# Regrouping of the gate-B and FoX-projection products, with Winograd operand forms built per contraction half and started earlier

A Trainium2 kernel in Tile, reviewed for correctness before it was run.

## The reference

~~~python
import jax, jax.numpy as jnp
from jax import lax
import numpy as np
D_MODEL = 1024
BATCH = 1
SEQ = 512
DEPTH = 1
GDN_HEADS = 8
GDN_DK = 128
GDN_DV = 128
GDN_CONV = 4
GDN_CHUNK = 64
FOX_HEADS = 8
FOX_DH = 128
FOX_BLOCK = 128
D_FF = 4 * D_MODEL
EPS = 1e-6
GDN_QK_W = GDN_HEADS * GDN_DK
GDN_V_W = GDN_HEADS * GDN_DV
FOX_W = FOX_HEADS * FOX_DH
IN_SPLITS = (GDN_QK_W, GDN_QK_W, GDN_V_W, GDN_V_W, GDN_HEADS, GDN_HEADS,
             FOX_W, FOX_W, FOX_W, FOX_HEADS, D_MODEL, D_MODEL)
N_IN = sum(IN_SPLITS)
kernel_name = "hybrid_gdn_fox_gated_merge_block"
def rmsnorm(x, g):
    xf = x.astype(jnp.float32)
    y = xf * lax.rsqrt(jnp.mean(xf * xf, axis=-1, keepdims=True) + EPS)
    return (y * g.astype(jnp.float32)).astype(x.dtype)
def l2norm(x):
    xf = x.astype(jnp.float32)
    return xf * lax.rsqrt(jnp.sum(xf * xf, axis=-1, keepdims=True) + EPS)
def to_heads(x, n_heads):
    b, t, w = x.shape
    return x.reshape(b, t, n_heads, w // n_heads).transpose(0, 2, 1, 3)
def causal_depthwise_conv(x, w):
    k_width = w.shape[0]
    t = x.shape[1]
    xp = jnp.pad(x, ((0, 0), (k_width - 1, 0), (0, 0)))
    y = xp[:, 0:t] * w[0]
    for i in range(1, k_width):
        y = y + xp[:, i:i + t] * w[i]
    return y
def gated_delta_rule_chunked(q, k, v, g, beta):
    b, h, t, dk = q.shape
    dv = v.shape[-1]
    c = GDN_CHUNK
    n = t // c
    q = q.reshape(b, h, n, c, dk)
    k = k.reshape(b, h, n, c, dk)
    v = v.reshape(b, h, n, c, dv)
    g = g.reshape(b, h, n, c)
    beta = beta.reshape(b, h, n, c)
    G = jnp.cumsum(g, axis=-1)
    diff = G[..., :, None] - G[..., None, :]
    tri_incl = jnp.tril(jnp.ones((c, c), dtype=bool))
    tri_strict = jnp.tril(jnp.ones((c, c), dtype=bool), -1)
    decay = jnp.where(tri_incl, jnp.exp(jnp.where(tri_incl, diff, 0.0)), 0.0)
    kk = jnp.einsum('bhncd,bhnsd->bhncs', k, k)
    a_mat = jnp.where(tri_strict, beta[..., None] * kk * decay, 0.0)
    eye = jnp.eye(c, dtype=jnp.float32)
    rhs = jnp.concatenate([v * beta[..., None], k * (beta * jnp.exp(G))[..., None]], axis=-1)
    a_full = jnp.broadcast_to(a_mat + eye, (b, h, n, c, c))
    sol = lax.linalg.triangular_solve(a_full, rhs, left_side=True, lower=True,
                                      unit_diagonal=True)
    value, k_cum = sol[..., :dv], sol[..., dv:]
    attn_intra = jnp.einsum('bhncd,bhnsd->bhncs', q, k) * decay
    q_dec = q * jnp.exp(G)[..., None]
    g_last = G[..., -1:]
    k_dec = k * jnp.exp(g_last - G)[..., None]
    chunk_decay = jnp.exp(g_last[..., 0])
    def step(s, inp):
        value_c, kcum_c, attn_c, qdec_c, kdec_c, dec_c = inp
        v_new = value_c - jnp.einsum('bhcd,bhde->bhce', kcum_c, s)
        o = (jnp.einsum('bhcd,bhde->bhce', qdec_c, s)
             + jnp.einsum('bhcs,bhse->bhce', attn_c, v_new))
        s = s * dec_c[..., None, None] + jnp.einsum('bhcd,bhce->bhde', kdec_c, v_new)
        return s, o
    xs = tuple(jnp.moveaxis(a, 2, 0) for a in (value, k_cum, attn_intra, q_dec, k_dec, chunk_decay))
    s0 = jnp.zeros((b, h, dk, dv), jnp.float32)
    _, o = lax.scan(step, s0, xs)
    return jnp.moveaxis(o, 0, 2).reshape(b, h, t, dv)
def forgetting_attention(q, k, v, log_f):
    t = q.shape[2]
    cum = jnp.cumsum(log_f, axis=-1)
    scale = FOX_DH ** -0.5
    outs = []
    for i in range(t // FOX_BLOCK):
        q0 = i * FOX_BLOCK
        q1 = q0 + FOX_BLOCK
        s = (jnp.einsum('bhqd,bhkd->bhqk', q[:, :, q0:q1], k[:, :, :q1]) * scale
             + cum[:, :, q0:q1, None] - cum[:, :, None, :q1])
        mask = (q0 + jnp.arange(FOX_BLOCK))[:, None] >= jnp.arange(q1)[None, :]
        p = jax.nn.softmax(jnp.where(mask, s, -jnp.inf), axis=-1)
        outs.append(jnp.einsum('bhqk,bhkd->bhqd', p, v[:, :, :q1]))
    return jnp.concatenate(outs, axis=2)
def setup_inputs(seed: int = 0) -> dict:
    key = jax.random.key(seed)
    ks = jax.random.split(key, 20)
    f32 = jnp.float32
    def nrm(k, shape, fan_in):
        return jax.random.normal(k, shape, f32) * (fan_in ** -0.5)
    def gain(k, shape):
        return 1.0 + 0.02 * jax.random.normal(k, shape, f32)
    dt = jnp.exp(jax.random.uniform(ks[5], (DEPTH, GDN_HEADS), f32,
                                    minval=float(np.log(1e-3)), maxval=float(np.log(1e-1))))
    return {
        "x": jax.random.normal(ks[0], (BATCH, SEQ, D_MODEL), f32),
        "norm_mix_g": gain(ks[1], (DEPTH, D_MODEL)),
        "w_in": nrm(ks[2], (DEPTH, D_MODEL, N_IN), D_MODEL),
        "gdn_conv_w": nrm(ks[3], (DEPTH, GDN_CONV, 2 * GDN_QK_W + GDN_V_W), GDN_CONV),
        "gdn_a_log": jnp.log(jax.random.uniform(ks[4], (DEPTH, GDN_HEADS), f32, minval=1.0, maxval=16.0)),
        "gdn_dt_bias": dt + jnp.log(-jnp.expm1(-dt)),
        "gdn_norm_g": gain(ks[6], (DEPTH, GDN_DV)),
        "fox_q_norm_g": gain(ks[7], (DEPTH, FOX_DH)),
        "fox_k_norm_g": gain(ks[8], (DEPTH, FOX_DH)),
        "fox_f_bias": jax.random.uniform(ks[9], (DEPTH, FOX_HEADS), f32, minval=2.0, maxval=6.0),
        "w_proj_gdn": nrm(ks[10], (DEPTH, GDN_V_W, D_MODEL), GDN_V_W),
        "w_proj_fox": nrm(ks[11], (DEPTH, FOX_W, D_MODEL), FOX_W),
        "w_out": nrm(ks[12], (DEPTH, D_MODEL, D_MODEL), D_MODEL),
        "norm_mlp_g": gain(ks[13], (DEPTH, D_MODEL)),
        "w_up": nrm(ks[14], (DEPTH, D_MODEL, D_FF), D_MODEL),
        "w_down": nrm(ks[15], (DEPTH, D_FF, D_MODEL), D_FF),
    }
def reference(x, norm_mix_g, w_in, gdn_conv_w, gdn_a_log, gdn_dt_bias, gdn_norm_g,
              fox_q_norm_g, fox_k_norm_g, fox_f_bias, w_proj_gdn, w_proj_fox, w_out,
              norm_mlp_g, w_up, w_down):
    f32 = jnp.float32
    b, t, _ = x.shape
    split_idx = [int(i) for i in np.cumsum(IN_SPLITS)[:-1]]
    for l in range(DEPTH):
        u = rmsnorm(x, norm_mix_g[l])
        proj = u @ w_in[l]
        (gq, gk, gv, gz, ga, gb, fq, fk, fv, ff, gate_a, gate_b) = jnp.split(proj, split_idx, axis=-1)
        qkv = jax.nn.silu(causal_depthwise_conv(jnp.concatenate([gq, gk, gv], axis=-1), gdn_conv_w[l]))
        cq, ck, cv = jnp.split(qkv, [GDN_QK_W, 2 * GDN_QK_W], axis=-1)
        qh = l2norm(to_heads(cq, GDN_HEADS)) * (GDN_DK ** -0.5)
        kh = l2norm(to_heads(ck, GDN_HEADS))
        vh = to_heads(cv, GDN_HEADS).astype(f32)
        beta = jax.nn.sigmoid(gb.astype(f32)).transpose(0, 2, 1)
        g = (-jnp.exp(gdn_a_log[l].astype(f32))
             * jax.nn.softplus(ga.astype(f32) + gdn_dt_bias[l].astype(f32))).transpose(0, 2, 1)
        o_a = gated_delta_rule_chunked(qh, kh, vh, g, beta).transpose(0, 2, 1, 3)
        z = gz.reshape(b, t, GDN_HEADS, GDN_DV).astype(f32)
        o_a = rmsnorm(o_a, gdn_norm_g[l]) * jax.nn.silu(z)
        y_a = o_a.reshape(b, t, GDN_V_W).astype(x.dtype) @ w_proj_gdn[l]
        fqh = rmsnorm(to_heads(fq, FOX_HEADS), fox_q_norm_g[l]).astype(f32)
        fkh = rmsnorm(to_heads(fk, FOX_HEADS), fox_k_norm_g[l]).astype(f32)
        fvh = to_heads(fv, FOX_HEADS).astype(f32)
        log_f = jax.nn.log_sigmoid(ff.astype(f32) + fox_f_bias[l].astype(f32)).transpose(0, 2, 1)
        o_b = forgetting_attention(fqh, fkh, fvh, log_f).transpose(0, 2, 1, 3)
        y_b = o_b.reshape(b, t, FOX_W).astype(x.dtype) @ w_proj_fox[l]
        merged = jax.nn.sigmoid(gate_a) * y_a + jax.nn.sigmoid(gate_b) * y_b
        h = x + merged @ w_out[l]
        hn = rmsnorm(h, norm_mlp_g[l])
        x = h + jnp.square(jax.nn.relu(hn @ w_up[l])) @ w_down[l]
    return x
_drawn_inputs = setup_inputs
def setup_inputs(seed=0):
    import zlib
    import numpy as np
    out = dict(_drawn_inputs(seed))
    spreads = {}
    factors = {'norm_mix_g': 4.378,
     'gdn_norm_g': 8.0,
     'fox_q_norm_g': 8.0,
     'fox_k_norm_g': 8.0,
     'norm_mlp_g': 12.158}
    for name, (base, spread) in spreads.items():
        noise = np.random.default_rng([zlib.crc32(name.encode()), seed]).standard_normal(out[name].shape)
        drawn = base * np.exp(spread * noise) if base else spread * noise
        out[name] = __import__('jax').numpy.asarray(drawn.astype(out[name].dtype))
    for name, factor in factors.items():
        out[name] = (out[name] * factor).astype(out[name].dtype)
    return out
~~~

## The kernel before

This version passed the check below.

Parts that the change does not touch are left out, as marked.

~~~python
from contextlib import ExitStack
import concourse.bass as bass
import concourse.tile as tile
from concourse import mybir
from concourse.masks import (make_causal_mask, make_identity,
                             make_lower_triangular, make_upper_triangular)
F32 = mybir.dt.float32
F32R = mybir.dt.float32r
AF = mybir.ActivationFunctionType
ALU = mybir.AluOpType
AX = mybir.AxisListType
PSUM = bass.MemoryType.PSUM
DRAM = bass.MemoryType.DRAM
P = 128
T = 512
D = 1024
KT = D // P
H = 8
NCH = T // P
EPS = 1e-6
NPG = 50
NACC = 12
NMM = 3
NZX = 5
DC = 2
NWARM = 10
NZ1 = 5
LA_NEW = 6
LA_RAW = 3
LA_SPLIT = 2
INV_STEP = 2500
def hybrid_block(tc, a, out):
    nc = tc.nc
    ctx = ExitStack()
    cp = ctx.enter_context(tc.tile_pool(name="cp", bufs=1))
    pgp = ctx.enter_context(tc.tile_pool(name="pgp", bufs=NPG))
    wraw = ctx.enter_context(tc.tile_pool(name="wraw", bufs=3))
    whl = ctx.enter_context(tc.tile_pool(name="whl", bufs=4))
    smp = ctx.enter_context(tc.tile_pool(name="smp", bufs=8))
    drp = ctx.enter_context(tc.tile_pool(name="drp", bufs=1, space=DRAM))
    mix = ExitStack()
    cm = mix.enter_context(tc.tile_pool(name="cm", bufs=1))
    rwp = mix.enter_context(tc.tile_pool(name="rwp", bufs=3))
    atp = mix.enter_context(tc.tile_pool(name="atp", bufs=1))
    sbp = mix.enter_context(tc.tile_pool(name="sbp", bufs=1))
    fxp = mix.enter_context(tc.tile_pool(name="fxp", bufs=2))
    psx = ExitStack()
    pmm = psx.enter_context(tc.tile_pool(name="pmm", bufs=NMM, space=PSUM))
    pat = psx.enter_context(tc.tile_pool(name="pat", bufs=8 - NMM, space=PSUM))
# ... lines 50 to 53 left out
    TAGS = {"junk": 2, "proj": 3}
    TAGS_OF = {"relu": "proj", "z": "proj", "sg": "proj", "sq": "junk"}
    FOX_TAGS = ("bias", "p", "pTs")
    def page(dt=F32, s="pg"):
        if s in FOX_TAGS:
            return fxp.tile([P, T], dt, tag=s, name=nm(s))
        tag = TAGS_OF.get(s, s)
        if tag in TAGS:
            return pgp.tile([P, T], dt, tag=tag, name=nm(s), bufs=TAGS[tag])
        return pgp.tile([P, T], dt, tag="pg", name=nm(s))
    KEEP = ("ones", "expo", "ident", "c_norm_mlp_g", "rs_h", "ss_h")
    def const(shape, s, dt=F32):
        return (cp if s in KEEP else cm).tile(shape, dt, tag=s, name=s)
    def small(n, s="sm"):
        return smp.tile([P, n], F32, tag="sm", name=nm(s))
    def mmps(s="mm"):
        return pmm.tile([P, T], F32, tag="mm", name=nm(s))
    def atps(s="at"):
        return pat.tile([P, T], F32, tag="at", name=nm(s))
    def v3(ap, n):
        return ap.rearrange("p (a b) -> p a b", a=n)
    def bc(ap, n):
        return ap.unsqueeze(2).to_broadcast(list(ap.shape) + [n])
    def cs(c):
        return slice(c * P, (c + 1) * P)
    mm = nc.tensor.matmul
    vec, act, pool = nc.vector, nc.scalar, nc.gpsimd
    def transposes(src, s):
        pt = atps(s)
        for c in range(NCH):
            nc.tensor.transpose(pt[:, cs(c)], src[:, cs(c)], ident)
        return pt
    tasks = []
    def tick():
        for t in list(tasks):
            try:
                next(t)
            except StopIteration:
                tasks.remove(t)
    def finish(*which):
        while any(t in tasks for t in which):
            tick()
    def start(gen):
        tasks.append(gen)
        return gen
    seq = [("w_ab", 0)] + [("w_z", i) for i in range(NZ1)]
    for g in range(2):
        if g:
            seq += [("w_z", i) for i in range(NZ1, H)]
        seq += [("w_gdn", g * 12 + i) for i in range(12)]
        seq += [("w_fox", g * 12 + i) for i in range(12)]
    seq += [("w_ga", i) for i in range(KT)] + [("w_pg", i) for i in range(KT)]
    for i in range(KT):
        seq += [("w_gb", i), ("w_pf", i)]
    NC, NSUB = 4, 2
    ORDER = {"w_o": ("P1", "P5", "P6", "P2", "P3", "P7", "P4"), "w_u": ("P1", "P2", "P5", "P6", "P3", "P7", "P4"),
             "w_d": ("P1", "P5", "P6", "P3", "P7", "P2", "P4")}
    FACTOR = {"P1": (0, None), "P2": (3, None), "P5": (1, "P1"), "P6": (2, "P5"), "P3": (2, None), "P7": (1, "P3"),
              "P4": (3, "P6")}
    def product_units(w, c):
        return [(p, (w, c, s_)) for p in ORDER[w] for s_ in range(NSUB)]
    seq += product_units("w_o", 0)
    for c in range(NC):
        seq += product_units("w_u", c) + product_units("w_d", c)
    raws, units = {}, []
    pos = [0]
    factors = {}
    fresh = [None, None]
    def load(n):
        nme, i = seq[n]
        if nme in FACTOR:
            w, c, s_ = i
            q, old = FACTOR[nme]
            if old is None:
                raw = fresh[s_].tile([P, D], F32, tag="raw", name=nm("draw"))
                nc.sync.dma_start(raw, a[w][c, q, s_])
            else:
                raw = factors[old, i]
                nc.gpsimd.dma_start(raw, a[w][c, q, s_], accum_op=ALU.add)
            factors[nme, i] = raw
            raws[n] = raw, [slice(0, D)]
            return
        w = 256 if nme == "w_ab" else D
        raw = wraw.tile([P, D], F32, tag="raw", name=nm("raw"))
        cuts = [slice(0, 512), slice(512, D)] if 0 < n < 3 else [slice(0, w)]
        for c in cuts:
            nc.sync.dma_start(raw[:, c], a[nme][i][:, c])
        raws[n] = raw, cuts
    def prefetch_raw(n):
        for m in range(pos[0], min(len(seq), n)):
            if m not in raws:
                load(m)
    def prefetch_new(n):
        for m in range(pos[0], min(len(seq), n)):
            if m not in raws and seq[m][0] in FACTOR and FACTOR[seq[m][0]][1] is None and fresh[0]:
                load(m)
    def prefetch_split(n):
        while len(units) < min(len(seq), n):
            raw, cuts = raws[len(units)]
            hi = whl.tile([P, D], F32R, tag="hi", name=nm("hi"))
            if not units:
                h3 = v3(hi[:, 0:512], KT)
                r3 = v3(raw[:, 0:256], KT)
                act.copy(h3[:, :, 0:32], r3)
                vec.tensor_tensor(h3[:, :, 32:64], r3, h3[:, :, 0:32].bitcast(F32), op=ALU.subtract)
                units.append((hi, None))
                continue
            lo = whl.tile([P, D], F32R, tag="lo", name=nm("lo"))
            for c in cuts:
                act.copy(hi[:, c], raw[:, c])
                vec.tensor_tensor(lo[:, c], raw[:, c], hi[:, c].bitcast(F32), op=ALU.subtract)
            units.append((hi, lo))
    def unit(nme):
        n = pos[0]
        assert seq[n][0] == nme, (seq[n], nme)
        pos[0] += 1
        prefetch_raw(n + 1 + LA_RAW)
# ... lines 171 to 173 left out
    def dense(nme, rhi, rlo, cols=P):
        hi, lo = unit(nme)
        ps = mmps()
        o = ps[:cols, :]
        for k in range(KT):
            w = hi[:, k * cols:(k + 1) * cols]
            mm(o, w, rhi(k), start=(k == 0), stop=False)
            mm(o, w, rlo(k), start=False, stop=False)
        tick()
        for k in range(KT):
            mm(o, lo[:, k * cols:(k + 1) * cols], rhi(k), start=False, stop=(k == KT - 1))
        return ps
    def split(src, scale=None, dst=None):
        hi, lo = dst or (page(F32R, "hi")[:, :], page(F32R, "lo")[:, :])
        if scale is None:
            act.copy(hi, src)
            vec.tensor_tensor(lo, src, hi.bitcast(F32), op=ALU.subtract)
        else:
            act.activation(hi, src, AF.Copy, scale=scale)
            vec.scalar_tensor_tensor(lo, src, scale, hi.bitcast(F32),
                                     op0=ALU.mult, op1=ALU.subtract)
        return hi, lo
    ones = const([P, P], "ones")
    vec.memset(ones, 1.0)
    warm = const([P, 1], "warm")
    act.copy(warm, ones[:, 0:1])
    expo = const([P, 16], "expo")
    vec.memset(expo, -0.5)
# ... lines 202 to 210 left out
    def small_row(name, n):
        t = const([P, n], "c_" + name)
        nc.sync.dma_start(t, a[name].partition_broadcast(P))
        return t
    mix_g = small_in("norm_mix_g", [P, KT], nc.gpsimd)
    xt = [page(s="x") for _ in range(KT)]
    for k in range(KT):
        nc.sync.dma_start(xt[k], a["xT"][k])
        if k < 2:
# ... lines 220 to 227 left out
    fk_g = small_in("fox_k_norm_g", [P, 1])
    mlp_g = small_in("norm_mlp_g", [P, KT])
    upper = const([P, P], "upper")
    make_upper_triangular(nc, upper, diag=True)
# ... lines 232 to 238 left out
    for b in range(4):
        act.copy(blk_id[b * 32:(b + 1) * 32, :], ident[b * 32:(b + 1) * 32, b * 32:(b + 1) * 32])
    fqs = const([P, 1], "fqs")
    pool.tensor_scalar(fqs, fq_g, float(P) ** -0.5, None, op0=ALU.mult)
# ... lines 243 to 249 left out
    def inv_rms(pss, rs, rb):
# ... lines 251 to 255 left out
        for c in range(NCH):
            mm(prb[:, cs(c)], rs[:, c:c + 1].to_broadcast([P, P]), ident, start=True, stop=True)
        act.copy(rb, prb)
    uhi, ulo = [page(F32R, "uhi") for _ in range(KT)], [page(F32R, "ulo") for _ in range(KT)]
    rs = const([P, NCH], "rs")
    rb = const([P, T], "rb")
# ... lines 262 to 272 left out
    for pool_, tag, n in early:
        t = pool_.tile([P, n * T], F32R, tag=tag, name=nm("xs"))
        spots += [t[:, i * T:(i + 1) * T] for i in range(n)]
    sqs = page(s="proj")
    for k in range(KT):
        xs.append(split(xt[k], mix_g[:, k:k + 1], dst=spots[2 * k:2 * k + 2] if k < 3 else None))
        if k < 2:
            prefetch_split(2 + k)
        sq = page(s="sq") if k else sqs
        act.activation(sq, xt[k], AF.Square)
        if k:
            vec.tensor_tensor(sqs, sqs, sq, op=ALU.add)
    first = [unit("w_ab"), unit("w_z"), unit("w_z")]
    fps = [mmps() for _ in first]
    for k in range(KT):
        w = first[0][0][:, k * 64:(k + 1) * 64]
        mm(fps[0][:64, :], w, xh(k), start=(k == 0), stop=False)
        mm(fps[0][:64, :], w, xl(k), start=False, stop=(k == KT - 1))
        for (hi, lo), o in zip(first[1:], fps[1:]):
            mm(o, hi[:, cs(k)], xh(k), start=(k == 0), stop=False)
            mm(o, hi[:, cs(k)], xl(k), start=False, stop=False)
            mm(o, lo[:, cs(k)], xh(k), start=False, stop=(k == KT - 1))
    pss = sumsq(sqs)
    def normalise():
        for k in range(KT):
            pool.tensor_tensor(xt[k], xt[k], rb, op=ALU.mult)
            split(xt[k], mix_g[:, k:k + 1], dst=(uh(k), ul(k)))
# ... lines 300 to 309 left out
    rowd = drp.tile([3, NCH, H, P], F32, tag="rowd", name="rowd")
    def rowc(t):
        return t[:, :].unsqueeze(1).to_broadcast([P, NCH, H])
    def gates(ps):
        abT = page(s="abT")
        act.copy(abT[:64, :], ps[:64, :])
        yield from inv_rms(pss, rs, rb)
        start(normalise())
# ... lines 318 to 330 left out
        ee = const([P, NCH, 16], "ee")
        vec.scalar_tensor_tensor(ee, yy, -1.0, yy, op0=ALU.mult, op1=ALU.min)
        act.activation(ee, ee, AF.Exp)
        yield
# ... lines 335 to 349 left out
        vec.tensor_scalar(gf[:, :, 8:16], gf[:, :, 8:16], -1.0, None, op0=ALU.mult)
        act.copy(ghi, gf[:, :, 0:8])
        vec.tensor_tensor(glo, gf[:, :, 0:8], ghi[:, :, :].bitcast(F32), op=ALU.subtract)
        yield
        pc = atps("cum")
# ... lines 355 to 375 left out
        nc.sync.dma_start(rowd[:, :, :, :].rearrange("k c h t -> (k c h) t"), rowsT)
        vec.tensor_tensor(kds, tot[:, :, 0:8], cum[:, :, 0:8], op=ALU.subtract)
        act.activation(kds, kds, AF.Exp)
        act.activation(dec, tot[:, :, 0:8], AF.Exp)
        vec.scalar_tensor_tensor(nbe, beta, -1.0, rows[:, 0], op0=ALU.mult, op1=ALU.mult)
    def row_tile(src, v=None):
        t = rwp.tile([P, T], F32, tag="row", name=nm("row"))
        nc.sync.dma_start(v3(t[:, :], NCH) if v else t, src)
        return t
    def row_page(kind, h):
        return row_tile(rowd[kind, :, h, :].partition_broadcast(P), True)
    G = 4
    NI = G * NCH
    B = 32
    ssqa = const([P, NCH, H], "ssqa")
    omd = drp.tile([H, P, T], F32, tag="omd", name="omd")
    obd = drp.tile([H, P, T], F32, tag="obd", name="obd")
    def uppers(shape=(P, NCH, P)):
        return upper[:, :].unsqueeze(1).to_broadcast(list(shape))
    def decays(g, box, after=None):
        while after is not None and after in tasks:
            yield
        hs = range(g * G, g * G + G)
# ... lines 399 to 417 left out
        for h in hs:
            br = row_page(1, h)
            eb = page(s="eb")
            pool.tensor_tensor(eb, box[h][0], br, op=ALU.mult)
            box[h].append(eb)
            yield
    def project(h, j):
# ... lines 425 to 433 left out
        return y
    def head(h, AT, q, k, v, box, res):
        pk = transposes(k, "ktm")
        junk = page(s="junk")
# ... lines 438 to 454 left out
        kT = page(s="kT")
        act.copy(kT, pk2)
        yield
        while len(box.get(h, ())) < 2:
            yield
        em, eb = box[h]
# ... lines 461 to 473 left out
        pool.tensor_tensor(q, q, er, op=ALU.mult)
        res[hi_] = (kT, q, kn, vb, am)
    HB = B // 2
    x_id = const([P, B * HB], "x_id")
    def invert(AT):
        bl = [slice(b * B, (b + 1) * B) for b in range(4)]
        dg = page(s="dg")
        for b in range(4):
            act.copy(v3(dg[bl[b], :], NI), AT[bl[b], :, bl[b]])
        yield
        E_ = sbp.tile([P, B * B], F32, tag="sub", name=nm("E"))
        vec.transpose(E_[:, :].rearrange("p (c d i) -> p c d i", c=B, d=2),
                      dg[:, :].rearrange("p (i c) -> p c i", i=NI).unsqueeze(2).to_broadcast([P, B, 2, NI]))
        X_ = page(s="X")
# ... lines 488 to 492 left out
        for j in range(B - 1):
            r, n = B - 1 - j, j // 2 + 1
            tmp = smp.tile([P, 144], F32, tag="tmp", name=nm("tmp"), bufs=2)
            t3 = tmp[:, 0:r * n].rearrange("p (a b) -> p a b", a=r)
            vec.tensor_tensor(t3, E3[:, j + 1:, j:j + 1].to_broadcast([P, r, n]),
                              X3[:, j:j + 1, 0:n].to_broadcast([P, r, n]), op=ALU.mult)
            vec.tensor_tensor(X3[:, j + 1:, 0:n], X3[:, j + 1:, 0:n], t3, op=ALU.subtract)
            w += 2 * (130 + r * n)
            if w > INV_STEP:
# ... lines 502 to 506 left out
        XT = page(s="XT")
# ... lines 508 to 510 left out
        X2 = sbp.tile([P, NI, 64], F32, tag="sub", name=nm("X2"))
        pool.memset(X2[0:32, :, 32:64], 0.0)
        act.copy(X2[0:32, :, 0:32], Xd3[0:32, :, :])
        act.copy(X2[32:64, :, 32:64], Xd3[32:64, :, :])
        yield
        qs = page(s="Q")
        for p in range(2):
            b0, b1 = bl[2 * p], bl[2 * p + 1]
            pq = atps("Qp")
            for i in range(NI):
                mm(pq[b1, i * B:(i + 1) * B], AT[b0, i, b1], Xd3[b0, i, :], start=True, stop=True)
            (vec.tensor_copy if p else act.copy)(qs[b1, :], pq[b1, :])
        for b in range(4):
            act.copy(AT[bl[b], :, bl[b]], XT3[bl[b], :, :])
        yield
        for p in range(2):
            b0, b1 = bl[2 * p], bl[2 * p + 1]
            pq = atps("Tp")
            for i in range(NI):
                mm(pq[b0, i * B:(i + 1) * B], qs[b1, i * B:(i + 1) * B], XT3[b1, i, :], start=True, stop=True)
            act.mul(AT[b0, :, b1], v3(pq[b0, :], NI), -1.0)
        pq = atps("Tq")
        for i in range(NI):
            mm(pq[bl[1], i * B:(i + 1) * B], XT3[bl[1], i, :], qs[bl[1], i * B:(i + 1) * B], start=True, stop=True)
        vec.tensor_scalar(X2[bl[1], :, 0:32], v3(pq[bl[1], :], NI), -1.0, None, op0=ALU.mult)
        yield
# ... lines 537 to 552 left out
    def scan(g, AT, hd):
        st = None
        for c in range(NCH):
# ... lines 556 to 568 left out
            vn = page(s="vn")
            act.copy(vn, pv)
            yield
            if c < NCH - 1:
# ... lines 573 to 576 left out
                if c == 0:
                    vec.tensor_copy(sn, pS)
                else:
                    for i in range(G):
                        vec.scalar_tensor_tensor(sn[:, cs(i)], st[:, cs(i)], dec[:, c, g * G + i:g * G + i + 1],
# ... lines 582 to 587 left out
            om = page(s="om")
            act.copy(om, po)
            junk = page(s="junk")
            act.activation(junk, om, AF.Square)
# ... lines 592 to 602 left out
    def group_chain(g, AT, hd, heads):
        while any(t in tasks for t in heads):
            yield
        yield from invert(AT)
        yield from scan(g, AT, hd)
    def gdn_group(g, box):
        AT = atp.tile([P, NI, P], F32, tag="AT", name=nm("AT"))
        hd = [None] * G
        hts = []
        for i in range(G):
            h = g * G + i
            ys = []
            for j in range(3):
                ys.append(project(h, j))
                tick()
            hts.append(start(head(h, AT, *ys, box, hd)))
        return start(group_chain(g, AT, hd, hts))
    fq = []
    hold = [False]
    def fox_worker():
        done = 0
        while done < H:
            if done >= len(fq):
                yield
                continue
            if hold[0]:
                yield
                continue
            h, qk, vt = fq[done]
            done += 1
            sq = small(16, "fss")
            for half in range(2):
# ... lines 635 to 656 left out
            yield
            while not vt:
                yield
            po = None
            st = {}
            for step in range(NCH + 2):
# ... lines 663 to 681 left out
                if 0 <= i < NCH:
# ... lines 683 to 689 left out
                    pTs = page(s="pTs")
                    act.copy(pTs[:, :n], pT[:, :n])
                    st[i] = pTs
                i = step - 2
                if 0 <= i < NCH:
                    if po is None:
                        po = atps("fo")
                    for c in range(i + 1):
                        mm(po[:, cs(i)], vt[0][:, cs(c)], st[i][:, cs(c)], start=(c == 0), stop=(c == i))
                yield
            o = page(s="ob")
            act.copy(o, po)
            nc.sync.dma_start(obd[h], o)
    def fox_pair(hp):
        vts = ([], [])
        for pn in range(3):
            us = [unit("w_fox"), unit("w_fox")]
            pg2 = [page(s="fqk"), page(s="fqk")]
            for t2 in range(2):
                ps = mmps("fx")
                for tb in (2 * t2, 2 * t2 + 1):
                    o = ps[:, (tb % 2) * 256:(tb % 2 + 1) * 256]
                    for k in range(KT):
                        w = us[k // 4][0][:, (k % 4) * 256:(k % 4 + 1) * 256]
                        mm(o, uhi[k][:, cs(tb)], w, start=(k == 0), stop=False)
                        mm(o, ulo[k][:, cs(tb)], w, start=False, stop=False)
                    for k in range(KT):
                        mm(o, uhi[k][:, cs(tb)], us[k // 4][1][:, (k % 4) * 256:(k % 4 + 1) * 256], start=False,
                           stop=(k == KT - 1))
                    if tb % 2 == 0:
                        tick()
                if pn < 2:
                    act.copy(pg2[t2], ps)
                else:
                    for j in range(2):
                        (vec.tensor_copy if j else act.copy)(
                            v3(pg2[j][:, 2 * t2 * P:(2 * t2 + 2) * P], 2), v3(ps[:, :], 2)[:, :, cs(j)])
                tick()
            if pn < 2:
                fq.append((2 * hp + pn, pg2, vts[pn]))
            else:
                vts[0].append(pg2[0])
                vts[1].append(pg2[1])
    gt = start(gates(fps[0]))
    tick()
    tick()
    zd = drp.tile([H, P, T], F32, tag="zd", name="zd")
    def zgate(h):
        if h < 2:
            ps = fps[1 + h]
        elif h < NZX:
            ps = dense("w_z", xh, xl)
        else:
            ps = dense("w_z", uh, ul)
        z = page(s="proj")
# ... lines 745 to 748 left out
        nc.sync.dma_start(zd[h], z)
        tick()
    for h in range(NZ1):
        zgate(h)
    box = {}
    start(decays(0, box, gt))
    fw = start(fox_worker())
    ch0 = gdn_group(0, box)
    fox_pair(0)
    fox_pair(1)
    start(decays(1, box, ch0))
    for h in range(NZ1, H):
        zgate(h)
    hold[0] = True
    ch1 = gdn_group(1, box)
    hold[0] = False
    fox_pair(2)
    fox_pair(3)
    def lst(ts_, j):
        return lambda k: ts_[k][j]
    oa, sga = [], []
    def gate_gdn():
        zs = []
        for h in range(H):
            z = page(s="z")
            nc.sync.dma_start(z, zd[h])
            zs.append(z)
            if h % 4 == 3:
                yield
        for h in range(H):
            while h >= G and ch1 in tasks:
                yield
            om = row_tile(omd[h])
            yield
            pt = transposes(om, "omT")
            vec.scalar_tensor_tensor(zs[h], pt, gdn_g, zs[h], op0=ALU.mult, op1=ALU.mult)
            oa.append(split(zs[h]))
            yield
    gg = start(gate_gdn())
    for h in range(H):
        ps = dense("w_ga", uh, ul)
        sg = page(s="sga")
        act.copy(sg, ps)
        sga.append(sg)
        tick()
    finish(gg)
    ma = []
    finish(fw)
    for n in range(KT):
        act.activation(sga[n], sga[n], AF.Sigmoid)
    for n in range(KT):
        ps = dense("w_pg", lst(oa, 0), lst(oa, 1))
        vec.tensor_tensor(sga[n], ps, sga[n], op=ALU.mult)
        ma.append(sga[n])
        tick()
    obs = [split(row_tile(obd[h])) for h in range(H)]
    mix.close()
    fresh[:] = [wraw, ctx.enter_context(tc.tile_pool(name="draw", bufs=3))]
    accp = ctx.enter_context(tc.tile_pool(name="accp", bufs=NACC))
    def accpage(s):
        return accp.tile([P, T], F32, tag="acc", name=nm(s))
    def quarters(s):
        return [{(i, j): page(s=s) for j in range(2) for i in range(2)} for _ in range(NSUB)]
    def of_half(pg_, f):
        return pg_[:, f * 256:(f + 1) * 256]
    merged = quarters("m")
    for n in range(KT):
        s_, j, f = n // 4, n // 2 % 2, n % 2
        ps = dense("w_gb", uh, ul)
        sg = page(s="sg")
        act.activation(sg, ps, AF.Sigmoid)
        ps = dense("w_pf", lst(obs, 0), lst(obs, 1))
        vec.tensor_tensor(sg, ps, sg, op=ALU.mult)
        for i in range(2):
            pool.tensor_tensor(of_half(merged[s_][i, j], f), of_half(sg, i), of_half(ma[n], i), op=ALU.add)
    psx.close()
    pat = ctx.enter_context(tc.tile_pool(name="pall", bufs=8, space=PSUM))
    BANKS = {"P1": ("U", True), "P2": ("W", True), "P5": ("V", True), "P6": ("U", False), "P3": ("V", False),
             "P7": ("U", False), "P4": ("U", False)}
    accs = [[accpage("acc") for _ in range(2)] for _ in range(NCH)]
    for tb in range(NCH):
        for l in range(2):
            nc.sync.dma_start(accs[tb][l], a["x"][tb][:, l * T:(l + 1) * T])
    def act_forms(w, qs, res):
        s1 = [None] * NSUB
        for p in ORDER[w]:
            for s_ in range(NSUB):
                q = qs[s_]
                x = {"P1": (0, 0), "P2": (0, 1), "P4": (1, 1)}.get(p)
                if x is not None:
                    x = q[x]
                elif p == "P7":
                    x = q[1, 0]
                    vec.tensor_tensor(x, q[0, 0], x, op=ALU.subtract)
                else:
                    if p == "P5":
                        s1[s_] = accpage("s")
                    x = s1[s_]
                    if p == "P5":
                        vec.tensor_tensor(x, q[1, 0], q[1, 1], op=ALU.subtract)
                    elif p == "P6":
                        vec.tensor_tensor(x, x, q[0, 0], op=ALU.subtract)
                    else:
                        vec.tensor_tensor(x, q[0, 1], x, op=ALU.add)
                hi, lo = page(F32R, "shi"), page(F32R, "slo")
                act.copy(hi, x)
                vec.tensor_tensor(lo, x, hi[:, :].bitcast(F32), op=ALU.subtract)
                res[p, s_] = hi, lo
            yield
    def tokens_product(w, c, gen, forms, done):
        chains, left = {}, {(0, 0): 2, (0, 1): 2, (1, 1): 2, (1, 0): 2 if w == "w_o" else 1}
        def add(i, l, ps, op):
            for t in range(2):
                acc = accs[2 * i + t][l]
                vec.tensor_tensor(acc, acc, ps[t], op=op)
            left[i, l] -= 1
            if not left[i, l]:
                done(i, l)
        for n, p in enumerate(ORDER[w]):
            while len(forms) < NSUB * min(n + 3, len(ORDER[w])):
                next(gen, None)
            b, first = BANKS[p]
            if w == "w_o" and p == "P4":
                b, first = "X", True
            if first:
                chains[b] = [atps("down"), atps("down")]
            ps = chains[b]
            for s_ in range(NSUB):
                whi, wlo = unit(p)
                shi, slo = forms[p, s_]
                for f in range(2):
                    wh, wl = whi[:, f * T:(f + 1) * T], wlo[:, f * T:(f + 1) * T]
                    for t in range(2):
                        k = slice(f * 256 + t * P, f * 256 + (t + 1) * P)
                        last = s_ == NSUB - 1 and f == 1
                        mm(ps[t], shi[:, k], wh, start=first and s_ == 0 and f == 0, stop=False, skip_group_check=True)
                        mm(ps[t], slo[:, k], wh, start=False, stop=False, skip_group_check=True)
                        mm(ps[t], shi[:, k], wl, start=False, stop=last, skip_group_check=True)
                tick()
            if p in ("P1", "P2"):
                add(0, 0, ps, ALU.add)
            elif p == "P5":
                add(1, 1, ps, ALU.add)
            elif p == "P6":
                add(0, 1, ps, ALU.subtract)
            elif p == "P3":
                add(0, 1, ps, ALU.add)
            elif p == "P7":
                if w == "w_o":
                    add(1, 0, ps, ALU.add)
                add(1, 1, ps, ALU.subtract)
            else:
                add(1, 0, ps, ALU.add)
    hq = quarters("hq")
    hforms = {}
    hgen = act_forms("w_u", hq, hforms)
    rs_h = const([P, NCH], "rs_h")
    ss_h = const([P, NCH, 2], "ss_h")
    def normalise_h(i):
        sl = slice(2 * i, 2 * i + 2)
        for t in range(2):
            for l in range(2):
                junk = page(s="junk")
                act.activation(junk, accs[2 * i + t][l], AF.Square, accum_out=ss_h[:, 2 * i + t, l:l + 1])
        vec.tensor_tensor(rs_h[:, sl], ss_h[:, sl, 0], ss_h[:, sl, 1], op=ALU.add)
        vec.tensor_scalar(rs_h[:, sl], rs_h[:, sl], 1.0 / D, EPS, op0=ALU.mult, op1=ALU.add)
        rsq(rs_h[:, sl], rs_h[:, sl])
        yield
        for l in range(2):
            hn = []
            for t in range(2):
                x = page(s="proj")
                vec.tensor_scalar(x, accs[2 * i + t][l], rs_h[:, 2 * i + t:2 * i + t + 1], None, op0=ALU.mult)
                hn.append(x)
            yield
            for j in range(2):
                pt = atps("hnT")
                for f in range(2):
                    for t in range(2):
                        nc.tensor.transpose(pt[:, f * 256 + t * P:f * 256 + (t + 1) * P], hn[t][:, cs(2 * j + f)], ident)
                for f in range(2):
                    n = 4 * l + 2 * j + f
                    act.activation(of_half(hq[l][i, j], f), of_half(pt, f), AF.Copy, scale=mlp_g[:, n:n + 1])
            yield
        for _ in range(2 if i == 0 else 5):
            next(hgen)
            yield
    ready = [2, 2]
    def h_done(i, l):
        ready[i] -= 1
    def normalise():
        for i in range(2):
            while ready[i]:
                yield
            yield from normalise_h(i)
    ht = start(normalise())
    mforms = {}
    tokens_product("w_o", 0, act_forms("w_o", merged, mforms), mforms, h_done)
    while len(hforms) < 2 * NSUB:
        tick()
    def mlp_up(c):
        qs, chains, forms = quarters("act"), {}, {}
        gen = act_forms("w_d", qs, forms)
        def square(x):
            act.activation(x, x, AF.Square)
        for p in ORDER["w_u"]:
            b, first = BANKS[p]
            if first:
                chains[b] = [atps("up"), atps("up")]
            if p == "P5":
                finish(ht)
                if not forms:
                    next(gen)
            for s_ in range(NSUB):
                whi, wlo = unit(p)
                ps = chains[b][s_]
                for f in range(2):
                    o = of_half(ps, f)
                    for part, wx in ((0, whi), (1, whi), (0, wlo)):
                        for kb in range(4):
                            mm(o, wx[:, (2 * kb + f) * P:(2 * kb + f + 1) * P], of_half(hforms[p, kb // 2][part], kb % 2),
                               start=first and f == 0 and part == 0 and wx is whi and kb == 0, stop=wx is wlo and kb == 3,
                               skip_group_check=True)
                tick()
                q = qs[s_]
                if p == "P1":
                    act.copy(q[0, 0], ps)
                    continue
                elif p == "P2":
                    x = q[0, 0]
                    vec.tensor_tensor(x, x, ps, op=ALU.add)
                elif p == "P5":
                    act.copy(q[1, 1], ps)
                    continue
                elif p == "P6":
                    act.mul(q[0, 1], ps, -1.0)
                    continue
                elif p == "P3":
                    x = q[0, 1]
                    vec.tensor_tensor(x, x, ps, op=ALU.add)
                elif p == "P7":
                    x = q[1, 1]
                    vec.tensor_tensor(x, x, ps, op=ALU.subtract)
                elif p == "P4":
                    x = q[1, 0]
                    act.activation(x, ps, AF.Relu)
                    square(x)
                    continue
                act.activation(x, x, AF.Relu)
                square(x)
        return gen, forms
    def give(i, l):
        for tb in (2 * i, 2 * i + 1):
            nc.sync.dma_start(out[tb][:, l * T:(l + 1) * T], accs[tb][l])
    for c in range(NC):
        tokens_product("w_d", c, *mlp_up(c), give if c == NC - 1 else lambda i, l: None)
    assert not tasks and pos[0] == len(seq)
    ctx.close()
def _layout(inputs):
    import numpy as np
    f = {k: np.asarray(v) for k, v in inputs.items()}
    c = np.ascontiguousarray
    def units(w):
        n = w.shape[1] // P
        return c(w.reshape(KT, P, n, P).transpose(2, 1, 0, 3).reshape(n, P, D))
    w = f["w_in"][0]
    o = {}
    x = f["x"][0]
    o["xT"] = c(x.T.reshape(KT, P, T))
    ab = np.zeros((D, 32), w.dtype)
    ab[:, 0:16] = w[:, 4096:4112]
    ab[:, 16:24] = w[:, 7184:7192]
    o["w_ab"] = c(ab.reshape(KT, P, 32).transpose(1, 0, 2).reshape(1, P, KT * 32))
    qkv = w[:, 0:3072].reshape(D, 3, H, P).transpose(0, 2, 1, 3).reshape(D, 3072)
    o["w_gdn"] = units(qkv)
    o["conv"] = c(f["gdn_conv_w"][0].reshape(4, 3, H, P).transpose(3, 2, 1, 0).reshape(P, 24, 4))
    fx = w[:, 4112:7184].reshape(D, 3, H // 2, 2, P)
    pan = []
    for hp in range(H // 2):
        for j in range(2):
            pan.append(np.concatenate([fx[:, 0, hp, j], fx[:, 1, hp, j]], axis=1))
        pan.append(np.concatenate([fx[:, 2, hp, 0], fx[:, 2, hp, 1]], axis=1))
    pan = np.stack(pan)
    o["w_fox"] = c(pan.reshape(12, 2, 4, P, 256).transpose(0, 1, 3, 2, 4).reshape(24, P, D))
    o["w_z"] = units(w[:, 3072:4096])
    o["w_ga"] = units(w[:, 7192:8216])
    o["w_gb"] = units(w[:, 8216:9240])
    o["w_pg"] = units(f["w_proj_gdn"][0])
    o["w_pf"] = units(f["w_proj_fox"][0])
    quarters = ((0, 0), (0, 1), (1, 1), (1, 0))
    def tokens_quarters(w):
        n = w.shape[0] // D
        wq = w.reshape(n, 2, 2, 2, P, 2, T)
        return c(np.stack([wq[:, :, j, :, :, l] for j, l in quarters], 1).transpose(0, 1, 2, 4, 3, 5)
                 .reshape(n, 4, 2, P, D))
    o["w_o"] = tokens_quarters(f["w_out"][0])
    o["w_d"] = tokens_quarters(f["w_down"][0])
    wq = f["w_up"][0].reshape(2, 2, 2, P, 4, 2, 2, 2, P)
    o["w_u"] = c(np.stack([wq[:, j, :, :, :, :, l] for j, l in quarters], 0)
                 .transpose(4, 0, 5, 3, 1, 2, 6, 7).reshape(4, 4, 2, P, D))
    o["x"] = c(x.reshape(NCH, P, D))
    o["norm_mix_g"] = c(f["norm_mix_g"][0].reshape(KT, P).T)
    o["norm_mlp_g"] = c(f["norm_mlp_g"][0].reshape(KT, P).T)
    o["gdn_a_log"] = c(f["gdn_a_log"][0])
    o["gdn_dt_bias"] = c(f["gdn_dt_bias"][0])
# ... lines 1054 to 1057 left out
def kernel(**inputs):
# ... lines 1059 to 1063 left out
    aps = {n: nc.dram_tensor(n, v.shape, mybir.dt.from_np(v.dtype), kind="ExternalInput").ap()
           for n, v in arrays.items()}
    out = nc.dram_tensor("out", (NCH, P, D), F32, kind="ExternalOutput").ap()
# ... lines 1067 to 1071 left out
~~~

## The change

The eight `w_gb` products now run as one block, followed by the eight `w_pf` products, so the normalised input pages `uh`/`ul` have their last reader before the merge starts. The sigmoids of gate B are collected in `mg` and multiplied in as each `w_pf` product arrives. `act_forms` becomes one generator per contraction half. The seven operand forms of half 0 of `w_o` can then be made during the last four `w_pf` products, which leaves less vector and scalar work between the merge and the first `w_o` matmul. The MLP call sites move to the same per-half generators through `make`.

~~~diff
--- before.py
+++ after.py
@@ -102,10 +102,9 @@
             seq += [("w_z", i) for i in range(NZ1, H)]
         seq += [("w_gdn", g * 12 + i) for i in range(12)]
         seq += [("w_fox", g * 12 + i) for i in range(12)]
     seq += [("w_ga", i) for i in range(KT)] + [("w_pg", i) for i in range(KT)]
-    for i in range(KT):
-        seq += [("w_gb", i), ("w_pf", i)]
+    seq += [("w_gb", i) for i in range(KT)] + [("w_pf", i) for i in range(KT)]
     NC, NSUB = 4, 2
     ORDER = {"w_o": ("P1", "P5", "P6", "P2", "P3", "P7", "P4"), "w_u": ("P1", "P2", "P5", "P6", "P3", "P7", "P4"),
              "w_d": ("P1", "P5", "P6", "P3", "P7", "P2", "P4")}
     FACTOR = {"P1": (0, None), "P2": (3, None), "P5": (1, "P1"), "P6": (2, "P5"), "P3": (2, None), "P7": (1, "P3"),
@@ -801,8 +800,9 @@
         vec.tensor_tensor(sga[n], ps, sga[n], op=ALU.mult)
         ma.append(sga[n])
         tick()
     obs = [split(row_tile(obd[h])) for h in range(H)]
+    mg = []
     mix.close()
     fresh[:] = [wraw, ctx.enter_context(tc.tile_pool(name="draw", bufs=3))]
     accp = ctx.enter_context(tc.tile_pool(name="accp", bufs=NACC))
     def accpage(s):
@@ -810,53 +810,62 @@
     def quarters(s):
         return [{(i, j): page(s=s) for j in range(2) for i in range(2)} for _ in range(NSUB)]
     def of_half(pg_, f):
         return pg_[:, f * 256:(f + 1) * 256]
+    def act_forms(w, q, res, s_):
+        for p in ORDER[w]:
+            x = {"P1": (0, 0), "P2": (0, 1), "P4": (1, 1)}.get(p)
+            if x is not None:
+                x = q[x]
+            elif p == "P7":
+                x = q[1, 0]
+                vec.tensor_tensor(x, q[0, 0], x, op=ALU.subtract)
+            elif p == "P5":
+                x = s1 = accpage("s")
+                vec.tensor_tensor(x, q[1, 0], q[1, 1], op=ALU.subtract)
+            elif p == "P6":
+                x = s1
+                vec.tensor_tensor(x, x, q[0, 0], op=ALU.subtract)
+            else:
+                x = s1
+                vec.tensor_tensor(x, q[0, 1], x, op=ALU.add)
+            hi, lo = page(F32R, "shi"), page(F32R, "slo")
+            act.copy(hi, x)
+            vec.tensor_tensor(lo, x, hi[:, :].bitcast(F32), op=ALU.subtract)
+            res[p, s_] = hi, lo
+            yield
+    def make(forms, gens, *products):
+        for p in products:
+            for s_ in range(NSUB):
+                while (p, s_) not in forms:
+                    next(gens[s_])
     merged = quarters("m")
+    mforms = {}
+    mgens = [act_forms("w_o", merged[s_], mforms, s_) for s_ in range(NSUB)]
     for n in range(KT):
-        s_, j, f = n // 4, n // 2 % 2, n % 2
         ps = dense("w_gb", uh, ul)
         sg = page(s="sg")
         act.activation(sg, ps, AF.Sigmoid)
+        mg.append(sg)
+        tick()
+    for n in range(KT):
+        s_, j, f = n // 4, n // 2 % 2, n % 2
         ps = dense("w_pf", lst(obs, 0), lst(obs, 1))
+        sg = mg[n]
         vec.tensor_tensor(sg, ps, sg, op=ALU.mult)
         for i in range(2):
             pool.tensor_tensor(of_half(merged[s_][i, j], f), of_half(sg, i), of_half(ma[n], i), op=ALU.add)
+        for _ in range(2 if n >= 4 else 0):
+            next(mgens[0], None)
     psx.close()
     pat = ctx.enter_context(tc.tile_pool(name="pall", bufs=8, space=PSUM))
     BANKS = {"P1": ("U", True), "P2": ("W", True), "P5": ("V", True), "P6": ("U", False), "P3": ("V", False),
              "P7": ("U", False), "P4": ("U", False)}
     accs = [[accpage("acc") for _ in range(2)] for _ in range(NCH)]
     for tb in range(NCH):
         for l in range(2):
             nc.sync.dma_start(accs[tb][l], a["x"][tb][:, l * T:(l + 1) * T])
-    def act_forms(w, qs, res):
-        s1 = [None] * NSUB
-        for p in ORDER[w]:
-            for s_ in range(NSUB):
-                q = qs[s_]
-                x = {"P1": (0, 0), "P2": (0, 1), "P4": (1, 1)}.get(p)
-                if x is not None:
-                    x = q[x]
-                elif p == "P7":
-                    x = q[1, 0]
-                    vec.tensor_tensor(x, q[0, 0], x, op=ALU.subtract)
-                else:
-                    if p == "P5":
-                        s1[s_] = accpage("s")
-                    x = s1[s_]
-                    if p == "P5":
-                        vec.tensor_tensor(x, q[1, 0], q[1, 1], op=ALU.subtract)
-                    elif p == "P6":
-                        vec.tensor_tensor(x, x, q[0, 0], op=ALU.subtract)
-                    else:
-                        vec.tensor_tensor(x, q[0, 1], x, op=ALU.add)
-                hi, lo = page(F32R, "shi"), page(F32R, "slo")
-                act.copy(hi, x)
-                vec.tensor_tensor(lo, x, hi[:, :].bitcast(F32), op=ALU.subtract)
-                res[p, s_] = hi, lo
-            yield
-    def tokens_product(w, c, gen, forms, done):
+    def tokens_product(w, c, gens, forms, done):
         chains, left = {}, {(0, 0): 2, (0, 1): 2, (1, 1): 2, (1, 0): 2 if w == "w_o" else 1}
         def add(i, l, ps, op):
             for t in range(2):
                 acc = accs[2 * i + t][l]
@@ -864,10 +873,9 @@
             left[i, l] -= 1
             if not left[i, l]:
                 done(i, l)
         for n, p in enumerate(ORDER[w]):
-            while len(forms) < NSUB * min(n + 3, len(ORDER[w])):
-                next(gen, None)
+            make(forms, gens, *ORDER[w][:n + 3])
             b, first = BANKS[p]
             if w == "w_o" and p == "P4":
                 b, first = "X", True
             if first:
@@ -900,9 +908,9 @@
             else:
                 add(1, 0, ps, ALU.add)
     hq = quarters("hq")
     hforms = {}
-    hgen = act_forms("w_u", hq, hforms)
+    hgens = [act_forms("w_u", hq[s_], hforms, s_) for s_ in range(NSUB)]
     rs_h = const([P, NCH], "rs_h")
     ss_h = const([P, NCH, 2], "ss_h")
     def normalise_h(i):
         sl = slice(2 * i, 2 * i + 2)
@@ -929,10 +937,10 @@
                 for f in range(2):
                     n = 4 * l + 2 * j + f
                     act.activation(of_half(hq[l][i, j], f), of_half(pt, f), AF.Copy, scale=mlp_g[:, n:n + 1])
             yield
-        for _ in range(2 if i == 0 else 5):
-            next(hgen)
+        for p in ORDER["w_u"][:2] if i == 0 else ORDER["w_u"][2:]:
+            make(hforms, hgens, p)
             yield
     ready = [2, 2]
     def h_done(i, l):
         ready[i] -= 1
@@ -941,25 +949,23 @@
             while ready[i]:
                 yield
             yield from normalise_h(i)
     ht = start(normalise())
-    mforms = {}
-    tokens_product("w_o", 0, act_forms("w_o", merged, mforms), mforms, h_done)
+    tokens_product("w_o", 0, mgens, mforms, h_done)
     while len(hforms) < 2 * NSUB:
         tick()
     def mlp_up(c):
         qs, chains, forms = quarters("act"), {}, {}
-        gen = act_forms("w_d", qs, forms)
+        gens = [act_forms("w_d", qs[s_], forms, s_) for s_ in range(NSUB)]
         def square(x):
             act.activation(x, x, AF.Square)
         for p in ORDER["w_u"]:
             b, first = BANKS[p]
             if first:
                 chains[b] = [atps("up"), atps("up")]
             if p == "P5":
                 finish(ht)
-                if not forms:
-                    next(gen)
+                make(forms, gens, "P1")
             for s_ in range(NSUB):
                 whi, wlo = unit(p)
                 ps = chains[b][s_]
                 for f in range(2):
@@ -995,9 +1001,9 @@
                     square(x)
                     continue
                 act.activation(x, x, AF.Relu)
                 square(x)
-        return gen, forms
+        return gens, forms
     def give(i, l):
         for tb in (2 * i, 2 * i + 1):
             nc.sync.dma_start(out[tb][:, l * T:(l + 1) * T], accs[tb][l])
     for c in range(NC):
~~~

## The check

The check is the build for the chip, then a run in the instruction-level simulator with its race detector on. The run must end, and the outputs must be finite and agree with the reference within bounds. The ways it can end:

A. it passes
B. a data race: two accesses to the same memory (SBUF, PSUM or DRAM) that nothing orders, a PSUM bank conflict among them
C. a semaphore race: a wait that different increments can meet, or an increment or clear that is not ordered with a wait and can change what the wait sees
D. deadlock or hang: instructions wait on each other for ever, whether the build finds the cycle, the simulator stops, or the run times out
E. NaN or inf turns up in an output or on the way
F. wrong values: finite, but they differ from the reference by more than the check allows
G. a read of memory that was never written or still holds another tile's data, or an access out of bounds
H. the build refuses the kernel: no space, an operand or instruction that the hardware rules do not allow, or a check of the builder such as low-precision accumulation
I. the chip stops the program with an error

## The review, before the run

**Least trusted place: the lifetime of the pages in `mg`.** The new first loop does `sg = page(s="sg")`, `act.activation(sg, ps, AF.Sigmoid)`, `mg.append(sg)` for eight values of n. None of these pages is consumed until the second loop, at `vec.tensor_tensor(sg, ps, sg, op=ALU.mult)` and the two `pool.tensor_tensor` calls.

The slot class decides this. `TAGS_OF = {"relu": "proj", "z": "proj", "sg": "proj", "sq": "junk"}` maps "sg" to "proj", and `TAGS = {"junk": 2, "proj": 3}` gives that tag three slots. The diff changes neither line. An "sg" page therefore does not come from the 50 "pg" pages. Eight pages must be live at once in three slots if the code order of the two loops is kept.

In the old loop each sg died within its own iteration, so three slots were enough.

**Tracing the slots.**
- sg[0], sg[1] and sg[2] take the three "proj" slots.
- sg[3] cannot be written until sg[0] is released. Its last readers are the pool additions of `w_pf` product 0.
- That product needs a PSUM tile from `mmps()`: tag "mm", `NMM = 3`. Tiles of this tag are first written in code order, so `w_pf[0]` follows all eight `w_gb` tiles.
- The banks of `w_gb[0..2]` are drained by sg[0..2]. `w_gb[3]`, `w_gb[4]` and `w_gb[5]` then fill the three "mm" banks, and each waits for a sigmoid that has no slot.
- `w_gb[6]` finds no bank, so `w_pf[0]` never gets one, and sg[0] is never released.

The cycle is sg[3] → release of sg[0] → `w_pf[0]` → an "mm" bank → sigmoid of `w_gb[3]` → sg[3]. Reordering other ready work cannot break it, because both tags keep their first-write order. The `tick()` added to the loop only advances Python generators and releases nothing. The scheduler should report this at build time.

**Checked and found safe.**
- Unit order: `seq` now lists eight `w_gb` then eight `w_pf`, matching the two loops, so the assertion in `unit` holds. Prefetch of FACTOR units still comes after `fresh[:]` is set.
- "pg" pages: during the `w_gb` loop, `uh`/`ul` use 16, `obs` 16 and `ma` 8, which is 40. Afterwards `uh`/`ul` free 16. Then `merged` takes 8 and the early forms 14, giving 46 of 50. With sg in "pg", the `w_gb` loop would hold 48, which also fits. The page budget was evidently counted that way.
- `accp`: one "s" page for half 0, eight `accs`, one "s" for half 1, so 10 of 12. The early "s" is allocated after `accp` exists.
- Early forms: `merged[0]` is complete in trace order after n = 3, and the generator first advances at n = 4. Eight `next` calls cover seven yields, and the default None absorbs the eighth.
- In-place forms keep their order within a half: P5 reads `q[1, 0]` before P7 overwrites it, and `s1` goes P5, P6, P3. The halves share no pages, so splitting the generator does not change the arithmetic.
- `make` asks for prefixes of ORDER, so `next(gens[s_])` is not called past the end. `normalise_h` makes P1 and P2 for both halves first, so `while len(hforms) < 2 * NSUB` ends.
- `make(forms, gens, "P1")` in `mlp_up` runs after w_u's P2 has finished `q[0, 0]`, as before.
- Data races: all accesses go through tile dependencies, and no manual semaphore is touched.
- Numerics: the same products, sums and splits are formed. PSUM start/stop flags are unchanged.

Chances: A 4%, B 0.5%, C 0.5%, D 91%, E 0.5%, F 1%, G 0.5%, H 1.5%, I 0.5%.

Forecast: D.

## The result

The version deadlocked.

~~~text
DeadlockException: Deadlock detected!
Tile draw_1230_6688 (needed by I-6689, InstDMACopy from kernel.py::128) is waiting for a slot of tag 'raw' of pool 'draw' (bufs=3); all of that tag's slots are held by draw_1138_6252, draw_1198_6518, draw_1208_6563.
Tile sg_1103_6012 (needed by I-6013, InstActivation from kernel.py::847) is waiting for a slot of tag 'proj' of pool 'pgp' (bufs=3); all of that tag's slots are held by sg_1088_5913, sg_1093_5946, sg_1098_5979.
Tile hi_1125_6148 (needed by I-6150, InstTensorCopy from kernel.py::162) is waiting for a slot of tag 'hi' of pool 'whl' (bufs=4); all of that tag's slots are held by hi_1105_6016, hi_1110_6049, hi_1115_6082, hi_1120_6115.
Tile mm_1117_6086 (needed by I-6087, InstMatmult from kernel.py::179) is waiting for a slot of tag 'mm' of pool 'pmm' (bufs=3); all of that tag's slots are held by mm_1102_5987, mm_1107_6020, mm_1112_6053.
Tile raw_1132_6214 (needed by I-6215, InstDMACopy from kernel.py::139) is waiting for a slot of tag 'raw' of pool 'wraw' (bufs=3); all of that tag's slots are held by raw_1119_6113, raw_1124_6146, raw_1128_6180.
If the tiles on a line above must be live at the same time, raise bufs= for their tag or give some of them another tag.
  line 1073, in kernel: with tile.TileContext(nc, schedule_with_timeline_sim=True) as tc:
~~~

## The repair

A later version passed the same check. Against the failing version:

~~~diff
--- before.py
+++ after.py
@@ -837,19 +837,19 @@
         for p in products:
             for s_ in range(NSUB):
                 while (p, s_) not in forms:
                     next(gens[s_])
     merged = quarters("m")
     mforms = {}
     mgens = [act_forms("w_o", merged[s_], mforms, s_) for s_ in range(NSUB)]
     for n in range(KT):
         ps = dense("w_gb", uh, ul)
-        sg = page(s="sg")
+        sg = page(s="sgb")
         act.activation(sg, ps, AF.Sigmoid)
         mg.append(sg)
         tick()
     for n in range(KT):
         s_, j, f = n // 4, n // 2 % 2, n % 2
         ps = dense("w_pf", lst(obs, 0), lst(obs, 1))
         sg = mg[n]
         vec.tensor_tensor(sg, ps, sg, op=ALU.mult)
         for i in range(2):
~~~

## Why

The fault is a lifetime that grew beyond its slot class. The new first loop holds every gate page for a later loop:

`sg = page(s="sg")`, `act.activation(sg, ps, AF.Sigmoid)`, `mg.append(sg)`

`TAGS_OF` sends "sg" to the tag "proj", and `TAGS = {"junk": 2, "proj": 3}` gives that tag three slots. Before the change, each page was written and last read in one trip, so three slots rotated. After it, eight pages are written before the first is read for the last time. That last read is the pool addition behind the first `w_pf` product.

**Code order.** Tile names carry a running number. Each trip of the `w_gb` loop creates raw, hi, lo, mm and sg, which is five names and matches the spacing of the sg and mm names.
- sg_1088, sg_1093 and sg_1098 belong to trips 0 to 2.
- mm_1102 and sg_1103 belong to trip 3.
- mm_1107 belongs to trip 4, mm_1112 to trip 5 and mm_1117 to trip 6.
- Trip 7 ends with sg_1123. The first `w_pf` trip therefore creates raw_1124, hi_1125, lo_1126 and an mm tile numbered 1127; its raw, hi and lo tiles are prefetches for later units.

The three held sg pages must be the first three, because none can be released before that `w_pf` product runs.

**The cycle.**
1. sg_1103 is later in code than its three holders and needs one of their slots.
2. A holder is freed only after a `w_pf` product, later in code than all of these.
3. That product's bank comes after mm_1117 in first-write order, and mm_1117 waits for one of three "mm" banks.
4. The oldest of those, mm_1102, is freed by the sigmoid that writes sg_1103.

The "proj" and "mm" lines of the message are this cycle. The "hi", "raw" and "draw" lines fit prefetched weights queued behind the stopped products. The first two `w_pf` trips create no sg, so four names each, and raw_1132 is by that count created in the third `w_pf` trip. How far ahead hi tiles are split lies in lines left out, so the unit behind each held hi tile is not pinned.

**The repair.** One line changes, to `sg = page(s="sgb")`. The name "sgb" is in none of `FOX_TAGS`, `TAGS_OF` and `TAGS`, so `page` falls through to the tag "pg" with `NPG = 50` slots. Eight live pages then fit: during the `w_gb` loop `uh`/`ul` take 16, `obs` 16, `ma` 8 and the gates 8, which is 48. The sigmoids can then drain every bank and the `w_pf` products run. This cures the fault, since it provides the slots the lifetimes need, and the repaired version passed the check.

The reordered `seq` goes with the split of the loop, but neither it nor the per-half `act_forms`, `make` and the early `next(mgens[0], None)` calls had to change. They stand unchanged in the version that passed. Moving the `w_pf` trips back into the `w_gb` loop, with `seq` put back to match, or raising "proj" to eight or more slots, would also break the cycle; both are not run, and the second must also fit in SBUF.

## On a chip

As written, nothing reaches a chip: the message shows the build's scheduler raising `DeadlockException` as the TileContext closes, so no program is produced. The cause is nevertheless real and not a checker's scruple, because the code needs more gate pages alive at once than the three slots it provides. This rests on the tool message and the code.

## The review in hindsight

The review was right, and the deciding step was to look up the slot class before counting pages: "An "sg" page therefore does not come from the 50 "pg" pages. Eight pages must be live at once in three slots." It then followed the second resource and showed why the first `w_pf` product could never get a bank. Its prediction that sg[3] waits and that `w_gb[6]` finds no bank matches sg_1103 and mm_1117 in the message.

One count was not made, and the verdict did not need it. The review counted 46 of 50 "pg" pages for the merge phase with the gates outside that class, and checked the gates in "pg" only for the `w_gb` loop. Adding eight to 46 would give 54. That sum is too high, since one `ma` page and one gate page die per `w_pf` trip: in the last trip the count is 16 for `obs`, 1 and 1 for those, 8 for `merged` and at most 14 for the forms, which is 40. The passing repair agrees.

## What to carry to other kernels

When one loop is split into two and a tile is passed between them, look up the tile's tag and slot count, through any alias table, and compare it with the number now alive at once. A pool with many free slots elsewhere does not help a tag that has its own small count. Then follow the consumer: if it needs a second limited resource, such as PSUM banks handed out in first-write order, the stalled producers can hold all of that too and close a cycle.
